# A transformer layer over prompt and sample tokens with attention and pooling

A Trainium2 kernel in Tile, and a series of changes to it. Each change is traced through the code, then its result is given.

The kernel streams weights from DRAM, splits weights and activations into high and low parts, and sums three TensorE products per tile in PSUM. While `project` issues the projections of one head pair, `tick` interleaves steps of the generators `prompt_steps` and `sample_steps`, paced by the counters in `clock`. Prompt attention adds a relative bias read from `fd` with a skew, and sample attention streams cached keys and values through three `kv` slots. A pooling mixer follows, and the feed-forward multiplies 2 by 2 blocks with seven products in the class `Winograd`. Tiles of one tag share slots, and the framework derives every semaphore from the tile accesses in code order.

## The inputs

The reference program's inputs, by name, type and shape:

~~~text
x_prompt: float32 [1, 512, 2048]
x_sample: float32 [8, 4, 2048]
cache_k: float32 [1, 8, 2048, 16, 64]
cache_v: float32 [1, 8, 2048, 16, 64]
state_pool: float32 [1, 8, 15, 1024]
rel_bias: float32 [32, 16]
norm_mix: float32 [1, 2048]
w_in: float32 [1, 2048, 4096]
w_pool: float32 [1, 4, 256, 256]
pool_scale: float32 [1, 1024]
w_out: float32 [1, 2048, 2048]
norm_ffn: float32 [1, 2048]
w_gate: float32 [1, 2048, 5632]
w_up: float32 [1, 2048, 5632]
w_down: float32 [1, 5632, 2048]
norm_final: float32 [2048]
~~~

## The kernel

This version passes the check below. Parts that the changes do not touch are left out, as marked.

~~~python
import math
from collections import deque
from contextlib import ExitStack
import numpy as np
import concourse.bass as bass
import concourse.tile as tile
from concourse import mybir
F32 = mybir.dt.float32
F32R = mybir.dt.float32r
AF = mybir.ActivationFunctionType
ALU = mybir.AluOpType
AX = mybir.AxisListType
PSUM = bass.MemoryType.PSUM
DRAM = bass.MemoryType.DRAM
P = 128
DM = 2048
KT = DM // P
SEQ = 512
DB, DT = 8, 4
NS = DB * DT
TOK = SEQ + NS
HALF = TOK // 2
H, DH = 16, 64
FF = 5632
NFF = FF // P
NB = 32
WC = 2048
EPS = 1e-6
NEG = -1.0e30
CONFIGS = ((128, 1), (512, 4), (2048, 16))
POOL_W = (2, 4, 8, 16)
PST = 15
KEYS = [i for i in range(WC - 512) if i % 16 < DT] + list(range(WC - 512, WC))
NK = len(KEYS)
NJ = NK // P
NL = NK + NS
HL = NL // 2
NK1 = HL - NS
PIECE = 2048
U_ORDER = [6, 7, 4, 5, 2, 3, 0, 1]
CHUNK = 12
F_ORDER = list(range(12)) + list(range(22, 34)) + list(range(12, 21)) + list(range(34, 37)) + [21] + list(range(37, 44))
def bucket(d):
    if d < NB // 2:
        return max(d, 0)
    v = np.log(np.float32(d) / np.float32(NB // 2)) / np.float32(math.log(WC / (NB // 2))) * np.float32(NB // 2)
    return min(NB // 2 + int(v), NB - 1)
def mult(d):
    return sum(1 for w, s in CONFIGS if 0 <= d <= w and d % s == 0)
def split12(x):
    m, e = np.frexp(np.float64(x))
    hi = np.ldexp(np.round(m * 4096) / 4096, e)
    return np.float32(hi), np.float32(np.float64(x) - hi)
# ... lines 54 to 96 left out
class Stream:
    def __init__(self, nc, pool, units, width, ahead_dma, ahead_prep, held):
        self.nc, self.pool, self.units, self.width = nc, pool, units, width
        self.ahead_dma, self.ahead_prep, self.held = ahead_dma, ahead_prep, held
        self.nd = self.nh = self.np = self.nu = 0
        self.lead = 1
        self.raw, self.parts = {}, {}
    def load(self, upto):
        while self.nd < min(len(self.units), upto):
            ap = self.units[self.nd]
            t = self.pool.tile([P, self.width, P], F32, tag="raw", name="raw", bufs=self.ahead_dma)
            self.nc.sync.dma_start(t[:, :ap.shape[1]], ap)
            self.raw[self.nd] = (t, ap.shape[1])
            self.nd += 1
    def prep(self, upto):
# ... lines 112 to 114 left out
        while self.np < upto:
            while self.nh < min(len(self.units), self.np + 1 + self.lead):
                self.load(self.nh + 1)
                t, n = self.raw.pop(self.nh)
                hi = self.pool.tile([P, self.width, P], F32R, tag="whi", name="whi", bufs=bufs)
# ... lines 120 to 123 left out
            lo = self.pool.tile([P, self.width, P], F32R, tag="wlo", name="wlo", bufs=bufs - 1)
# ... lines 125 to 127 left out
    def next(self):
        self.prep(self.nu + 1 + self.ahead_prep)
        self.load(self.np + self.ahead_dma)
        return self.take()
    def take(self):
        r = self.parts.pop(self.nu)
        self.nu += 1
        return r
def program(ctx, tc, a):
    nc = tc.nc
    ctx.enter_context(tc.manual_schedule())
    def pool(name, side="left", **k):
        return tc.tile_pool(name=name, bufs=1, side=side, **k)
    cst = ctx.enter_context(pool("cst"))
    dr = ctx.enter_context(tc.tile_pool(name="dr", bufs=1, space=DRAM))
    pacc = ctx.enter_context(tc.tile_pool(name="pacc", bufs=1, space=PSUM))
    dma = nc.sync.dma_start
    gains = cst.tile([P, 3, KT], F32, name="gains")
    nc.scalar.dma_start(gains, a["gains"])
    ident = cst.tile([P, P], F32, name="ident")
    nc.scalar.dma_start(ident, a["ident"])
    ones = cst.tile([P, 1], F32, name="ones")
    nc.gpsimd.memset(ones, 1.0 / DM)
    fd = dr.tile([H, 640], F32, name="fd")
    mixd = [dr.tile([P, TOK], F32, name=f"mixd{i}") for i in range(KT)]
    x1d = [dr.tile([P, TOK], F32, name=f"x1d{i}") for i in range(KT)]
    def two(t):
        return t.rearrange("p (a b) -> p a b", a=2)
    def acc_tile():
        return pacc.tile([P, 2, 512], F32, tag="acc", name="acc", bufs=2)
    def mm3(acc, wh, wl, xh, xl, i, kt, start, stop):
        for h in range(2):
            c = slice(h * HALF, (h + 1) * HALF)
            o = acc[:, h, :HALF]
            nc.tensor.matmul(o, wh[:, i, :], xh[:, kt, c], start=start, stop=False)
            nc.tensor.matmul(o, wh[:, i, :], xl[:, kt, c], start=False, stop=False)
            nc.tensor.matmul(o, wl[:, i, :], xh[:, kt, c], start=False, stop=stop)
    eps = cst.tile([P, 1], F32, name="eps")
    nc.gpsimd.memset(eps, EPS)
    first = cst.tile([P, 1], F32, name="first")
    nc.scalar.activation(first, eps, AF.Copy)
    def inv_rms_steps(pool, ssum, banks, out=None):
        n = ssum.shape[1]
        full = n // P
        cols = [k * P for k in range(full)] + ([n - P] if n % P else [])
        m = banks[0][:, :len(cols)]
        for k, c in enumerate(cols):
            nc.tensor.matmul(m[:, k:k + 1], ssum[:, c:c + P], ones[:, :1], start=True, stop=True)
        yield
        v, s, r = (pool.tile([P, len(cols)], F32, name=x, tag=x) for x in ("rv", "rs", "rr"))
        nc.scalar.activation(s, m, AF.Sqrt, bias=eps)
        nc.vector.tensor_scalar(v, m, EPS, None, op0=ALU.add)
        nc.vector.reciprocal(r, s)
        nc.vector.tensor_mul(s, r, r)
        nc.vector.scalar_tensor_tensor(s, s, -0.5, v, op0=ALU.mult, op1=ALU.mult)
        nc.vector.scalar_tensor_tensor(r, s, 1.5, r, op0=ALU.add, op1=ALU.mult)
        yield
        yield
        for k, c in enumerate(cols):
            f = k * P
            w = min(P, n - f)
            o = banks[1][:, f:f + w] if f + w <= 512 else banks[0][:, :w]
            nc.tensor.matmul(o, r[:, k:k + 1].to_broadcast([P, P]), ident[:, f - c:f - c + w], start=True, stop=True)
        yield
        if out is not None:
            nc.vector.tensor_copy(out[:, :512], banks[1])
            nc.vector.tensor_copy(out[:, 512:], banks[0][:, :n - 512])
    def inv_rms(*args):
        for _ in inv_rms_steps(*args):
            pass
    UW = 4
    NU = KT // UW
# ... lines 200 to 218 left out
    hH = hp_.tile([P, KT, TOK], F32R, name="hH")
    hL = hp_.tile([P, KT, TOK], F32R, name="hL")
    rinv = hp_.tile([P, TOK], F32, name="rinv")
    ep = pa.enter_context(pool("ep"))
    psx = ExitStack()
    pS = psx.enter_context(tc.tile_pool(name="pS", bufs=1, space=PSUM))
    qT, kT, vT, spl = {}, {}, {}, {}
    def q_out(hp, acc):
        qT[hp] = ep.tile([P, TOK], F32, name="qT", tag="tA")
        nc.vector.scalar_tensor_tensor(two(qT[hp]), acc[:, :, :HALF], DH ** -0.5, two(rinv), op0=ALU.mult, op1=ALU.mult)
    def k_out(hp, acc):
        kT[hp] = ep.tile([P, TOK], F32, name="kT", tag="tB")
        nc.vector.tensor_mul(two(kT[hp]), acc[:, :, :HALF], two(rinv))
        dma(a["k"][hp], kT[hp])
    def project(acc):
        for u in range(NU):
            wh, wl, _ = ws.next()
            for i in range(UW):
                kt = UW * u + i
                mm3(acc, wh, wl, hH, hL, i, kt, kt == 0, kt == KT - 1)
                yield
    accq, acck = acc_tile(), acc_tile()
    with pool("st", side="right") as sp:
        rb33 = sp.tile([NB + 1, H], F32, name="rb33")
        nc.gpsimd.memset(rb33, 1.0)
        nc.scalar.dma_start(rb33[:NB], a["rel_bias"])
        c33 = sp.tile([NB + 1, 640], F32, name="c33")
        nc.scalar.dma_start(c33, a["c33"])
        f_sb = ep.tile([H, 640], F32, name="f_sb", tag="pm")
        ssum = sp.tile([P, TOK], F32, name="ssum")
        xts = [None] * KT
        def load_x(lo, hi):
            for kt in range(lo, hi):
                xts[kt] = sp.tile([P, TOK], F32, name="xt", tag="xt", bufs=KT)
                dma(xts[kt], a["xT"][kt])
        def norm_step(kt):
            x = xts[kt]
            gcol = gains[:, 0, kt:kt + 1]
            nc.scalar.activation(hH[:, kt, :], x, AF.Copy, scale=gcol)
            nc.vector.scalar_tensor_tensor(hL[:, kt, :], x, gcol, hH[:, kt, :].bitcast(F32), op0=ALU.mult,
                                           op1=ALU.subtract)
        def square_step(kt):
            if kt == 0:
                nc.scalar.activation(ssum, xts[kt], AF.Square)
            else:
                sq = sp.tile([P, TOK], F32, name="sq", tag="sq", bufs=2)
                nc.scalar.activation(sq, xts[kt], AF.Square)
                nc.vector.tensor_add(ssum, ssum, sq)
# ... lines 267 to 277 left out
        for u in range(NU):
            wq, wk = ws.take(), ws.take()
            for i in range(UW):
# ... lines 281 to 292 left out
                if kt == 8:
                    fps = pS.tile([P, 512], F32, tag="S", name="fps")
                    for h in range(2):
                        nc.tensor.matmul(fps[h * 32:h * 32 + H, :320], rb33, c33[:, 320 * h:320 * h + 320], start=True,
                                         stop=True)
                if kt == 10:
                    for h in range(2):
                        nc.vector.tensor_copy(f_sb[:, 320 * h:320 * h + 320], fps[h * 32:h * 32 + H, :320])
        ws.lead = 1
        dma(fd, f_sb)
        accv = pS.tile([P, 2, 512], F32, tag="samp", name="accv")
        racc = [pS.tile([P, 512], F32, tag=t, name="racc") for t in "ST"]
        rms = inv_rms_steps(sp, ssum, racc, rinv)
        for i, _ in enumerate(project(accv)):
            if i < 8:
                square_step(8 + i)
            elif i < 14:
                next(rms, None)
            elif i == 14:
                q_out(0, accq)
# ... lines 313 to 317 left out
    for g in range(4):
        for kh in range(2):
            for bl in range(4):
                pieces.append((a["ck0"] if kh == 0 else a["ck1"])[g, bl])
        for j in range(NJ):
            pieces.append(a["cv"][g, j])
    NBUF = 3
    loaded = deque()
    state = {"n": 0}
    rb4 = at.tile([P, H], F32, name="rb4")
    delta = at.tile([P, DT], F32, name="delta")
    bohR = at.tile([P, NL], F32R, name="bohR")
    browR = at.tile([16, NL], F32R, name="browR")
    selR = at.tile([16, P], F32R, name="selR")
    vmask = at.tile([P, 4, P], F32, name="vmask")
    sel64 = at.tile([P, 64], F32, name="sel64")
    btH = at.tile([P, 4, P], F32R, name="btH")
    btL = at.tile([P, 4, P], F32R, name="btL")
    qz = [at.tile([P, 2, 160], F32, name=f"qz{i}") for i in range(4)]
    qd = [at.tile([P, 2, 32], F32, name=f"qd{i}") for i in range(4)]
    kn = [at.tile([P, NS], F32, name=f"kn{i}") for i in range(4)]
    vn = [at.tile([P, P], F32, name=f"vn{i}") for i in range(4)]
    pt7 = at.tile([P, P], F32, name="pt7")
    rbH = at.tile([P, H], F32R, name="rbH")
    rbL = at.tile([P, H], F32R, name="rbL")
    kvp = [ra.enter_context(pool("kvp", side="right"))]
    def load_piece():
        n = state["n"]
        if n < len(pieces) and len(loaded) < NBUF:
            src = pieces[n]
            t = kvp[0].tile([P, PIECE], F32, tag="kv", name="kv", bufs=NBUF)
            w = src.shape[1] * src.shape[2]
            v = t[:, :w].rearrange("p (c k) -> p c k", c=src.shape[1])
            dma(v, src)
            loaded.append(v)
            state["n"] = n + 1
    for t in qz + qd + vn + [pt7]:
        nc.gpsimd.memset(t, 0.0)
    def setup_steps():
# ... lines 357 to 359 left out
        stage = kvp[0].tile([P, PIECE], F32, tag="kv", name="kv", bufs=NBUF)
# ... lines 361 to 370 left out
        nc.vector.tensor_sub(rbL, rb4, rbH.bitcast(F32))
        nc.scalar.activation(bohR, boh, AF.Copy)
        yield
        nc.scalar.activation(browR, brow, AF.Copy)
        yield
        nc.scalar.activation(selR, sel, AF.Copy)
        for src, dst in ((rbH, btH), (rbL, btL)):
            for g in range(4):
                load_piece()
                for hpl in range(2):
                    for hl in range(2):
                        h = 4 * g + 2 * hpl + hl
                        o = dst[:, g, hpl * 64:hpl * 64 + 64].rearrange("p (b l t) -> p b l t", b=DB, l=2)[:, :, hl]
                        nc.vector.tensor_scalar(o, delta[:, None, :].to_broadcast([P, DB, DT]),
                                                src[:, h:h + 1].bitcast(F32), None, op0=ALU.mult)
                yield
    def v_out(hp, acc):
        vT[hp] = at.tile([P, TOK], F32, name="vT", tag="vT", bufs=2)
        nc.vector.tensor_mul(two(vT[hp]), acc[:, :, :HALF], two(rinv))
        dma(a["v"][hp], vT[hp])
    ths = {}
    def bias_load(hp):
        ths[hp] = []
        for s in range(2):
            t = at.tile([P, SEQ], F32, name="th", tag=f"th{s}")
            dma(t, bass.AP(tensor=fd.tensor, offset=fd.offset + (2 * hp + s) * 640, ap=[[1, P], [1, SEQ]]))
            ths[hp].append(t)
    bias_load(0)
    def spread(hp):
        q, k = qT.pop(hp), kT.pop(hp)
        p = hp % 4
        for hl in range(2):
            r = slice(64 * hl, 64 * hl + 64)
            qs = q[r, SEQ:].rearrange("p (h b t) -> p h b t", h=2, b=4)
            z = qz[p][r].rearrange("p h (b c) -> p h b c", b=4)[:, :, :, 4 * hl:4 * hl + 4]
            nc.vector.tensor_copy(z, qs)
            d = qd[p][r].rearrange("p h (b c) -> p h b c", b=4)[:, :, :, 4 * hl:4 * hl + 4]
            nc.vector.tensor_copy(d, qs)
        nc.vector.tensor_copy(kn[p], k[:, SEQ:])
        spl[hp] = q, k
    def prompt_steps(hp):
        v = vT.pop(hp)
        qk = spl.pop(hp)
        qh, kh, ql, kl = (at.tile([P, SEQ], F32R, name=n, tag=n) for n in ("qh", "kh", "ql", "kl"))
        tiles4 = lambda t: t.rearrange("p (a b) -> p a b", a=4)
        qr = tiles4(qk[0][:, :SEQ])[:, :, ::-1]
        nc.scalar.activation(tiles4(qh), qr, AF.Copy)
        yield
        nc.vector.tensor_sub(tiles4(ql), qr, tiles4(qh.bitcast(F32)))
        nc.scalar.activation(kh, qk[1][:, :SEQ], AF.Copy)
        yield
        nc.vector.tensor_sub(kl, qk[1][:, :SEQ], kh.bitcast(F32))
        th = ths.pop(hp)
        pt = pS.tile([P, 4, P], F32, tag="S", name="tps")
        for j in range(4):
            nc.tensor.transpose(pt[:, j], v[:, j * P:(j + 1) * P], ident)
        vtok = at.tile([P, 4, P], F32, name="vtok", tag="vtok")
        nc.vector.tensor_copy(vtok, pt)
        yield
        pt = pS.tile([P, 4, P], F32, tag="T", name="tps")
        nc.tensor.transpose(pt[:NS, 0], v[:, SEQ:], ident)
        nc.vector.tensor_copy(vn[hp % 4][:NS], pt[:NS, 0])
        yield
        ptt = [at.tile([P, 3, SEQ], F32, name="ptt", tag=f"ptt{s}") for s in range(2)]
        probs, sms = {}, {}
        def scores(i):
            w = (i + 1) * P
            c = slice(i * P, (i + 1) * P)
            ps = [pS.tile([P, 512], F32, tag=t, name="S") for t in "ST"]
            for k, (q, x) in enumerate(((qh, kh), (qh, kl), (ql, kh))):
                for s in range(2):
                    r = slice(64 * s, 64 * s + 64)
                    nc.tensor.matmul(ps[s][:, :w], q[r, c], x[r, :w], start=(k == 0), stop=(k == 2))
            for s in range(2):
                prob = at.tile([P, SEQ], F32, name="prob", tag="prob", bufs=4)
                sm = at.tile([P, 4], F32, name="sm", tag="sm", bufs=4)
# ... lines 447 to 451 left out
        def scaled(n):
            w = (n // 2 + 1) * P
            sm = sms.pop(n)
            nc.vector.reciprocal(sm[:, 3:4], sm[:, 2:3])
            nc.vector.tensor_scalar(probs[n][:, :w], probs[n][:, :w], sm[:, 3:4], None, op0=ALU.mult)
        def turned(n):
            i, s = divmod(n, 2)
            prob = probs.pop(n)
            pt = pS.tile([P, 4, P], F32, tag="ST"[s], name="tps")
            for j in range(i + 1):
                nc.tensor.transpose(pt[:, j], prob[:, j * P:(j + 1) * P], ident)
            m = min(i + 1, 3)
            nc.vector.tensor_copy(ptt[s][:, :m, i * P:(i + 1) * P], pt[:, :m])
            if i == 3:
                nc.scalar.activation(ptt[s][:, 1, :P], pt[:, 3], AF.Copy)
        for i in range(5):
            if i < 4:
# ... lines 469 to 476 left out
                    scaled(2 * i + s)
                    yield
            yield
        if hp + 1 < H // 2:
            bias_load(hp + 1)
        po = pS.tile([P, 512], F32, tag="S", name="O")
        for j in range(4):
            for s in range(2):
                rhs = ptt[s][:, j, j * P:] if j < 3 else ptt[s][:, 1, :P]
                nc.tensor.matmul(po[64 * s:64 * s + 64, j * P:], vtok[:, j, 64 * s:64 * s + 64], rhs,
                                 start=(j == 0), stop=(j == 3), skip_group_check=True)
            if j % 2:
                yield
        m = at.tile([P, SEQ], F32, name="mp", tag="mp")
        nc.vector.tensor_copy(tiles4(m), tiles4(po)[:, :, ::-1])
        dma(mixd[hp][:, :SEQ], m)
        yield
    def sample_steps(g):
        ps = pS.tile([P, 2, 512], F32, tag="samp", name="SS")
        par = [(2 * g + hpl) % 4 for hpl in range(2)]
        for kh in range(2):
            o = ps[:, kh, :HL]
            ks = slice(kh * HL, (kh + 1) * HL)
            nc.tensor.matmul(o, btH[:, g], bohR[:, ks], start=True, stop=False, skip_group_check=True)
            if kh:
                for c in range(4):
                    nc.tensor.matmul(ps[32 * c:32 * c + 32, 1, NK1:HL], qd[par[c // 2]][:, c % 2],
                                     kn[par[c // 2]], start=False, stop=False, skip_group_check=True)
            for bl in range(0, 4, 2):
                kvs = [loaded.popleft() for _ in range(2)]
                for b, kv in enumerate(kvs):
                    for c in range(4):
                        nc.tensor.matmul(ps[32 * c:32 * c + 32, kh, :kv.shape[2]],
                                         qz[par[c // 2]][:, c % 2, 32 * (bl + b):32 * (bl + b) + 32], kv[:, c],
                                         start=False, stop=False, skip_group_check=True)
                for _ in kvs:
                    load_piece()
                yield 2
            nc.tensor.matmul(o, btL[:, g], bohR[:, ks], start=False, stop=False, skip_group_check=True)
            nc.tensor.matmul(o, selR, browR[:, ks], start=False, stop=True, skip_group_check=True)
            yield
        yield
        sm = at.tile([P, 4], F32, name="sm", tag="sms", bufs=2)
        prob = at.tile([P, NL], F32, name="sprob", tag="sprob")
        nc.vector.tensor_reduce(sm[:, 0:1], ps[:, :, :HL], axis=AX.XY, op=ALU.max)
        nc.vector.tensor_scalar(sm[:, 1:2], sm[:, 0:1], -1.0, None, op0=ALU.mult)
        yield
        nc.scalar.activation(prob.rearrange("p (a b) -> p a b", a=2), ps[:, :, :HL], AF.Exp, bias=sm[:, 1:2],
                             accum_out=sm[:, 2:3])
        yield
        yield
        nc.vector.reciprocal(sm[:, 3:4], sm[:, 2:3])
        nc.vector.tensor_scalar(prob, prob, sm[:, 3:4], None, op0=ALU.mult)
        yield
        yield
        ptr = at.tile([P, NJ, P], F32, name="ptr", tag="ptr")
        for half in range(2):
            pt = pS.tile([P, 4, P], F32, tag="T", name="tps")
            for jj in range(4):
                j = 4 * half + jj
                if j < NJ:
                    nc.tensor.transpose(pt[:, jj], prob[:, j * P:(j + 1) * P], ident)
                else:
                    nc.tensor.transpose(pt[:NS, jj], prob[:, j * P:], ident)
            if half == 0:
                nc.vector.tensor_copy(ptr[:, :4], pt)
# ... lines 543 to 546 left out
        pot = pS.tile([P, 2, 512], F32, tag="samp", name="SO")
        po = pot[:, 0]
        for j in range(NJ + 1):
            kv = loaded.popleft() if j < NJ else None
            for c in range(4):
                l = (ptr[:, j] if j < NJ else pt7)[:, 32 * c:32 * c + 32]
                if j < NJ:
                    r = kv.rearrange("p c (b f) -> p c b f", b=DB)[:, c // 2, 4 * (c % 2):4 * (c % 2) + 4]
                else:
                    r = vn[par[c // 2]][:, None, :].to_broadcast([P, 4, P])
                nc.tensor.matmul(po[32 * c:32 * c + 32, :].rearrange("p (b f) -> p b f", b=4), l, r,
                                 start=(j == 0), stop=(j == NJ), skip_group_check=True)
            if j < NJ:
                load_piece()
            if j % 2:
                yield 2
        vm = at.tile([P, 4, P], F32, name="vm", tag="vm")
        yield
        nc.vector.tensor_mul(vm, po.rearrange("p (b f) -> p b f", b=4), vmask)
        for _ in range(3):
            yield
        for b in range(4):
            nc.tensor.matmul(pot[:, 1, :64], vm[:, b], sel64, start=(b == 0), stop=(b == 3))
        m = at.tile([P, 64], F32, name="ms", tag="ms")
        nc.vector.tensor_copy(m, pot[:, 1, :64])
        for hpl in range(2):
            dma(mixd[2 * g + hpl][:, SEQ:], m[:, 32 * hpl:32 * hpl + 32])
        yield
    zH, zL = {}, {}
    PAD = 16
    psc = ep.tile([P, 8], F32, name="psc")
    rcnt = ep.tile([P, 16], F32, name="rcnt")
    sts = {}
    def state_load(ft):
        sts[ft] = ep.tile([P, DB, PST], F32, name="st", tag="st")
        dma(sts[ft], a["state"][:, ft])
    def u_out(ft, acc):
        g, w = ft // 2, POOL_W[ft // 2]
        st = sts.pop(ft)
        u = ep.tile([P, PAD + TOK], F32, name="u", tag="tA")
        nc.gpsimd.memset(u[:, :PAD], 0.0)
# ... lines 588 to 590 left out
        uc = ep.tile([P, DB, PST + DT], F32, name="uc", tag="uc")
# ... lines 592 to 598 left out
        z = ep.tile([P, TOK], F32, name="z", tag="tB")
        cur, sh, lvl = u, 1, 0
        while sh < w:
            lo = PAD - (w - 2 * sh)
            nxt = ep.tile([P, PAD + SEQ], F32, name="ps", tag=f"ps{lvl % 2}")
# ... lines 604 to 612 left out
        while sh < w:
            lo = PST - (w - 2 * sh)
            nxt = ep.tile([P, DB, PST + DT], F32, name="ss", tag=f"ss{lvl % 2}")
# ... lines 616 to 620 left out
        if ft % 2 == 0:
            zH[g] = ep.tile([P, 2, TOK], F32R, name="zH", tag="zH")
            zL[g] = ep.tile([P, 2, TOK], F32R, name="zL", tag="zL")
# ... lines 624 to 626 left out
    def pool_load(g):
        wpp[g] = ep.tile([P, 2, 256], F32, name="wpr", tag="wpr")
        dma(wpp[g], a["w_pool"][:, g])
    def pool_weights(g):
        raw = wpp[g]
        wH = ep.tile([P, 2, 256], F32R, name="wpH", tag="wpH")
        wL = ep.tile([P, 2, 256], F32R, name="wpL", tag="wpL")
        nc.scalar.activation(wH, raw, AF.Copy)
        nc.vector.tensor_sub(wL, raw, wH.bitcast(F32))
        wpp[g] = (wH, wL)
    def pool_out(g, psum, done):
# ... lines 638 to 640 left out
        for n in range(2):
            m = ep.tile([P, TOK], F32, name="pm", tag="pm")
            for h in range(2):
                o = psum[0].tile([P, 512], F32, tag="ST"[h] if psum[1] == 1 else "T", name="pout", bufs=psum[1])[:, :HALF]
# ... lines 645 to 654 left out
    def run(gen, n=10 ** 6):
        r = 0
        for _ in range(n):
            r = next(gen, -1)
            if r == -1:
                return -1
        return r or 0
    def finish(queue):
        while queue:
            run(queue.pop())
    SPAN = 3 * KT
    S_FROM, S_TO = 2 * SPAN, 28 * KT
    S_STEPS, P_STEPS = 4 * 16, 36
    clock = {"d": SPAN, "s": 0, "p": 0}
    samples = deque()
    setup = setup_steps()
    prompt = []
    def tick(lo, hi):
        clock["d"] += 1
        d = clock["d"]
        if d < S_FROM and d % 3 == 0:
            run(setup, 1)
        if d == S_FROM:
            run(setup)
        while prompt and clock["p"] < (d - lo) * P_STEPS / (hi - lo):
            clock["p"] += 1
            if run(prompt[0], 1) < 0:
                prompt.pop()
        while samples and clock["s"] < (d - S_FROM) * S_STEPS / (S_TO - S_FROM):
            r = run(samples[0], 1)
            if r < 0:
                samples.popleft()
            elif r == 0:
                break
            clock["s"] += r
    for hp in range(8):
        for out in (q_out, k_out, v_out):
            acc = accv
            if hp:
                acc = acc_tile()
                for _ in project(acc):
                    tick(SPAN * hp, SPAN * hp + SPAN - 2)
            if hp or out is v_out:
                out(hp, acc)
        finish(prompt)
        clock["p"] = 0
        spread(hp)
        prompt.append(prompt_steps(hp))
# ... lines 703 to 708 left out
    def to_dram(kt, m):
        dma(mixd[kt], m)
    def mix_in(kt, t):
        nc.scalar.activation(mH[:, kt], t, AF.Copy)
        nc.vector.tensor_sub(mL[:, kt], t, mH[:, kt].bitcast(F32))
    staged = deque()
    def mix_load():
        if mixes:
            kt = mixes.popleft()
            t = mx.tile([P, TOK], F32, name="mst", tag="mt", bufs=5)
            dma(t, mixd[kt])
            staged.append((kt, t))
# ... lines 721 to 725 left out
    for n, ft in enumerate(u_order):
        if n == 6:
# ... lines 728 to 734 left out
            mH = mp.tile([P, KT, TOK], F32R, name="mH")
            mL = mp.tile([P, KT, TOK], F32R, name="mL")
            pp[:] = [pb.enter_context(tc.tile_pool(name="pw", bufs=1, space=PSUM)), 2]
# ... lines 738 to 757 left out
    HK = KT // 2
    B11, B21, T2, T1, T3, T4 = range(6)
    bH = bL = None
    HF = NFF // 2
    class Winograd:
        P1, P2, P6, P5, P7, P4, P3 = range(7)
        ORDER = (P2, P6, P5, P7, P1, P4, P3)
        def __init__(self, pairs, raw, ops, sums, out):
            self.pairs, self.raw, self.ops, self.sums, self.out = pairs, raw, ops, sums, out
            seq = [(0, self.P1)]
            for i in range(len(pairs)):
                for p in self.ORDER:
                    seq.append((i + 1, p) if p == self.P1 else (i, p))
            self.seq = [x for x in seq if x[0] < len(pairs)]
            self.np = self.nh = self.nl = 0
            self.q, self.s, self.parts, self.bank, self.cp = {}, {}, {}, {}, {}
            self.later = deque()
        def load(self, upto):
            while self.nl < min(upto, len(self.pairs)):
                i = self.nl
                for u in range(2):
                    for what in ("a11", "a12", "a21", "a22"):
                        self.load_unit(i, what, u)
                self.nl += 1
        def load_unit(self, i, what, u):
            if (i, what, u) in self.q:
                return
            pool, tag, bufs = self.raw[{(0, "a12"): "a11", (1, "a11"): "a12"}.get((i, what), what)]
            t = pool.tile([P, UW, P], F32, name=what, tag=tag, bufs=bufs)
            w, n0, n1 = self.pairs[i]
            k = (HK if what[2] == "2" else 0) + UW * u
            dma(t, w[n1 if what[1] == "2" else n0][:, k:k + UW, :])
            self.q[i, what, u] = t
        def prep(self, upto):
            upto = min(upto, 2 * len(self.seq))
            while self.np < upto:
                while self.nh < min(2 * len(self.seq), self.np + 2) and self.ready(self.nh):
                    self.high()
                x, hi = self.parts[self.np]
                lo = wpa.tile([P, UW, P], F32R, tag="wlo", name="wlo", bufs=4)
                nc.vector.tensor_sub(lo, x, hi.bitcast(F32))
                self.parts[self.np] = (hi, lo)
                self.np += 1
        def ready(self, n):
            (i, p), u = self.seq[n // 2], n % 2
            return p not in (self.P6, self.P7, self.P4) or i < self.nl
        def high(self):
            if True:
                (i, p), u = self.seq[self.nh // 2], self.nh % 2
                r = lambda what: self.q[i, what, u]
                new = lambda tag: self.sums.tile([P, UW, P], F32, name=tag, tag=tag, bufs=2)
                if p == self.P1:
                    x = r("a11")
                elif p == self.P2:
                    x = r("a12")
                elif p == self.P6:
                    s1, x = new("s1"), new("s2")
                    nc.vector.tensor_add(s1, r("a21"), r("a22"))
                    nc.vector.tensor_sub(x, s1, r("a11"))
                    self.s[i, 1, u], self.s[i, 2, u] = s1, x
                elif p == self.P5:
                    x = self.s.pop((i, 1, u))
                elif p == self.P7:
                    x = new("s3")
                    nc.vector.tensor_sub(x, r("a11"), r("a21"))
                    del self.q[i, "a21", u], self.q[i, "a11", u]
                elif p == self.P4:
                    x = self.q.pop((i, "a22", u))
                else:
                    x = new("s3")
                    nc.vector.tensor_sub(x, self.q.pop((i, "a12", u)), self.s.pop((i, 2, u)))
                hi = wpa.tile([P, UW, P], F32R, tag="whi", name="whi", bufs=5)
                nc.scalar.activation(hi, x, AF.Copy)
                self.parts[self.nh] = (x, hi)
                self.nh += 1
        def run(self, between=None):
            for n, (i, p) in enumerate(self.seq):
# ... lines 835 to 838 left out
                if start:
                    self.bank[i, name] = pC.tile([P, 512], F32, name=name, tag=name, bufs=2 if name == "X" else 1)
                o = self.bank[i, name][:, :HALF]
                bh, bl = self.ops(p)
                for u in range(2):
# ... lines 844 to 848 left out
                    for j in range(UW):
                        k = UW * u + j
                        first, last = start and k == 0, k == HK - 1
                        nc.tensor.matmul(o, wh[:, j], bh[:, k], start=first, stop=False, skip_group_check=True)
                        nc.tensor.matmul(o, wh[:, j], bl[:, k], start=False, stop=False, skip_group_check=True)
                        nc.tensor.matmul(o, wl[:, j], bh[:, k], start=False, stop=last, skip_group_check=True)
                if between:
                    between(n)
                self.out(self, i, p, o)
    fc = ExitStack()
    pC = None
    gd = [dr.tile([P, 2, TOK], F32, name=f"gd{i}") for i in range(HF)]
    pairs = [(a[w], p, p + HF) for p in range(HF) for w in ("w_gate", "w_up")]
# ... lines 862 to 864 left out
    def ff_out(wn, i, p, o):
        if p == wn.P1:
            cur[i] = (fp if i % 4 == 0 else mx).tile([P, 2, TOK], F32, name="gu", tag="h" if i % 2 == 0 else "t")
        r = cur[i]
        c = lambda x, y: r[:, x, y * HALF:(y + 1) * HALF]
        if p in (wn.P1, wn.P6, wn.P7):
            t = fp.tile([P, HALF], F32, name="cp", tag=f"cp{p}")
            nc.scalar.activation(t, o, AF.Copy)
            wn.cp[i, p] = t
        if p == wn.P2:
            nc.vector.tensor_add(c(0, 0), o, wn.cp.pop((i, wn.P1)))
        elif p == wn.P7:
            nc.vector.tensor_add(c(1, 1), wn.bank[i, "Z"][:, :HALF], wn.cp.pop((i, wn.P7)))
        elif p == wn.P4:
            nc.scalar.activation(c(1, 0), o, AF.Copy)
        elif p == wn.P3:
            nc.vector.tensor_add(c(0, 1), o, wn.cp.pop((i, wn.P6)))
            for n in range(2):
                wn.later.append(lambda n=n: nc.vector.tensor_mul(r[:, n], r[:, n], rinv2))
            if i % 2 == 0:
                wn.later.append(lambda: nc.scalar.activation(r, r, AF.Silu))
            else:
                g = cur.pop(i - 1)
                del cur[i]
                for n in range(2):
                    wn.later.append(lambda n=n: nc.vector.tensor_mul(g[:, n], g[:, n], r[:, n]))
                wn.later.append(lambda: dma(gd[i // 2], g))
    xs = {}
    nts = [nt for i in range(HK) for nt in (i, i + HK)]
    def load_x2(n):
        if n < KT:
            xs[n] = mx.tile([P, TOK], F32, name="xr", tag="mt", bufs=5)
            dma(xs[n], a["xT"][nts[n]])
    later = deque()
    def flush(n=10 ** 6):
        while later and n:
            later.popleft()()
            n -= 1
    wn = Winograd(pairs, raws, lambda p: ops[p], None, ff_out)
    load_x2(0)
    for n, nt in enumerate(nts):
# ... lines 906 to 921 left out
        if bH is None:
# ... lines 923 to 925 left out
            bH = [bp.tile([P, HK, HALF], F32R, name=f"bH{i}", tag=f"bH{i}") for i in range(6)]
            bL = [bp.tile([P, HK, HALF], F32R, name=f"bL{i}", tag=f"bL{i}") for i in range(6)]
            rinv2 = bp.tile([P, TOK], F32, name="rinv2")
            ssum2 = bp.tile([P, TOK], F32, name="ssum2")
        if n == KT - 1:
            wn.prep(3)
        x1 = mx.tile([P, TOK], F32, name="x1", tag="mt", bufs=5)
        nc.vector.tensor_add(two(x1), acc[:, :, :HALF], two(xs.pop(n)))
        dma(x1d[nt], x1)
        if n % 2 == 0:
            h = mx.tile([P, 2, TOK], F32, name="h", tag="h")
        later.append(lambda n=n, nt=nt, h=h, x1=x1:
                     nc.scalar.activation(h[:, n % 2], x1, AF.Copy, scale=gains[:, 1, nt:nt + 1]))
        def square(n=n, x1=x1):
            if n == 0:
                nc.scalar.activation(ssum2, x1, AF.Square)
            else:
                sq = mx.tile([P, TOK], F32, name="sq2", tag="mt", bufs=5)
                nc.scalar.activation(sq, x1, AF.Square)
                later.append(lambda: nc.vector.tensor_add(ssum2, ssum2, sq))
        later.append(square)
        if n % 2:
            t = mx.tile([P, 4, HALF], F32, name="t", tag="t")
# ... lines 949 to 963 left out
    pC = fc.enter_context(tc.tile_pool(name="pC", bufs=1, space=PSUM))
# ... lines 965 to 968 left out
    b22H = fp.tile([P, HK, HALF], F32R, name="b22H")
    b22L = fp.tile([P, HK, HALF], F32R, name="b22L")
# ... lines 971 to 975 left out
    def between(n):
# ... lines 977 to 983 left out
        if 1 <= n < 5:
            for k in (2 * n - 2, 2 * n - 1):
                b22[k] = mx.tile([P, HALF], F32, name="b22", tag="mt", bufs=5)
# ... lines 987 to 996 left out
    def load_g(ci):
# ... lines 998 to 1000 left out
        def split():
            f, t, (gH, gL) = staged.popleft()
            nc.scalar.activation(gH[:, f], t, AF.Copy)
            return lambda: nc.vector.tensor_sub(gL[:, f], t, gH[:, f].bitcast(F32))
        low = None
        for f in range(n):
            if f % UW == 0:
                b = 3 * (ci % 2) + f // UW
                groups.append(tuple(bp.tile([P, UW, TOK], F32R, name=f"g{x}{b}", tag=f"b{x}{b}") for x in "HL"))
            t = mx.tile([P, TOK], F32, name="gst", tag="mt", bufs=5)
# ... lines 1011 to 1026 left out
    def between1(n):
        between(n)
        if n == N1 - 2:
            ws2.load(4)
        if n >= N1 - 8:
            run(g0, 1)
# ... lines 1033 to 1036 left out
    pac2 = ctx.enter_context(tc.tile_pool(name="pac2", bufs=1, space=PSUM))
    x2 = fq.tile([P, KT, TOK], F32, name="x2")
    ssum3 = fq.tile([P, TOK], F32, name="ssum3")
    flip = [0]
    def acc4():
        flip[0] ^= 1
        if flip[0]:
            return pac2.tile([P, 2, 512], F32, tag="acc2", name="acc2", bufs=2)
        return acc_tile()
    lastw, lastr = {}, {}
    def last_load(nt):
        if nt < KT:
            lastr[nt] = wpa.tile([P, UW, P], F32, tag="raw", name="raw", bufs=4)
            dma(lastr[nt], a["w_down"][nt][:, chunks[-1][0]:, :])
    def last_high(nt):
        if nt < KT:
            if nt % 4 == 0:
                b = (1, 2, 4, 5)[nt // 4]
                lastw[nt // 4] = [bp.tile([P, 17, P], F32R, name=f"w{x}{b}", tag=f"b{x}{b}") for x in "HL"]
            nc.scalar.activation(lastw[nt // 4][0][:, nt % 4 * UW:(nt % 4 + 1) * UW], lastr[nt], AF.Copy)
    def last_low(nt):
        if nt < KT:
            h, l = (x[:, nt % 4 * UW:(nt % 4 + 1) * UW] for x in lastw[nt // 4])
            nc.vector.tensor_sub(l, lastr.pop(nt), h.bitcast(F32))
# ... lines 1061 to 1088 left out
    def scaled(rinv3, h, nt, n):
        o = x2[:, nt:nt + n, h * HALF:(h + 1) * HALF]
        nc.vector.tensor_mul(o, o, rinv3[:, None, :].to_broadcast([P, n, HALF]))
        dma(a["y"][nt:nt + n, :, h * HALF:(h + 1) * HALF].rearrange("n p c -> p n c"), o)
    for h in range(2):
        c = slice(h * HALF, (h + 1) * HALF)
        for nt in range(KT):
# ... lines 1096 to 1112 left out
            else:
                sq = fq.tile([P, HALF], F32, name="sq3", tag="sq3", bufs=2)
# ... lines 1115 to 1126 left out
def kernel(**inputs):
# ... lines 1128 to 1131 left out
    def tiles(w):
        k, n = w.shape
        return con(w.reshape(k // P, P, n // P, P).transpose(2, 1, 0, 3))
# ... lines 1135 to 1156 left out
    a = {n: nc.dram_tensor(n, v.shape, mybir.dt.from_np(v.dtype), kind="ExternalInput").ap() for n, v in ins.items()}
    for n, s in outs.items():
        a[n] = nc.dram_tensor(n, s, F32, kind="ExternalOutput").ap()
# ... lines 1160 to 1171 left out
~~~

## The check

Each version is built for the chip and then run in the instruction-level simulator with its race detector on. The run must end, and the outputs must be finite and agree with the reference within bounds. A version can fail by a data race (a PSUM bank conflict among them), a semaphore race, a deadlock, NaN or inf, wrong values, a read of memory that it has not written, or a refusal by the build. The simulator fills memory that was never written with NaN and refuses most reads of bytes that still belong to an earlier tile. Tile gives a tile its slot at its first write; tiles of one tag take their slots in the order in which the code first writes them, while other ready work may be reordered; a deadlock over slots is found when the kernel is built.

## Change 1, to the kernel above

~~~diff
--- before.py
+++ after.py
@@ -874,9 +874,10 @@
         if p == wn.P2:
             nc.vector.tensor_add(c(0, 0), o, wn.cp.pop((i, wn.P1)))
         elif p == wn.P7:
-            nc.vector.tensor_add(c(1, 1), wn.bank[i, "Z"][:, :HALF], wn.cp.pop((i, wn.P7)))
+            nc.vector.scalar_tensor_tensor(c(1, 1), wn.bank[i, "Z"][:, :HALF], -1.0, wn.cp.pop((i, wn.P7)),
+                                           op0=ALU.mult, op1=ALU.subtract)
         elif p == wn.P4:
-            nc.scalar.activation(c(1, 0), o, AF.Copy)
+            nc.scalar.activation(c(1, 0), o, AF.Copy, scale=-1.0)
         elif p == wn.P3:
             nc.vector.tensor_add(c(0, 1), o, wn.cp.pop((i, wn.P6)))
             for n in range(2):
~~~

The change makes `ff_out` write `c(1, 1)` as minus bank `Z` minus the `P7` copy, and `c(1, 0)` as the `P4` result scaled by -1.0. Two things are to be checked: whether bank `Z` plus the `P7` copy is the negative of the lower-right block when `c(1, 1)` is written, and whether `o` at `P4` is the negative of the block that `c(1, 0)` must hold.

`scalar_tensor_tensor` computes (in0 op0 scalar) op1 in1; `norm_step` uses it so for `x` times `gcol` minus `hH`. The new `P7` line is bank `Z` times -1.0 minus the `P7` copy, the exact negative of the sum that `tensor_add` wrote. The diff leaves `high()`, the operands and the matmuls of `run` alone, so `Z` and the copy hold what they held in the kernel above. That kernel passes with the plain sum, so the sum is the lower-right block itself, and `c(1, 1)` now holds its negative.

At `P4` the bank behind `o` is also filled as in the kernel above, where a plain copy of it is `c(1, 0)`. With `scale=-1.0` this block is negated too.

Nothing later cancels the signs. Gate (even `i`) and up (odd `i`) are both negated in their second feature tile, and Silu is not odd: silu(-g) times -u is g·u·sigmoid(-g), where g·u·sigmoid(g) is needed. Half of the feature tiles in `gd` are wrong, and they feed `y` through `w_down`.

Verdict: it gives wrong values.

Result: the version gave wrong values.

~~~text
output 0 (1, 512, 2048): relative error 3.475e-01 (under 2e-2 is asked for); farthest at (0, 136, 576): 0.8536426424980164 for -0.9070585370063782
output 1 (8, 4, 2048): relative error 3.485e-01 (under 2e-2 is asked for); farthest at (4, 3, 1637): 1.8155593872070312 for 0.3184874951839447
output 2 (1, 1, 512, 16, 64): relative error 4.494e-07 (under 2e-2 is asked for); farthest at (0, 0, 209, 12, 19): 1.865710735321045 for 1.865707516670227
output 3 (1, 1, 512, 16, 64): relative error 4.517e-07 (under 2e-2 is asked for); farthest at (0, 0, 312, 10, 20): 2.3611059188842773 for 2.361102819442749
output 4 (1, 1, 15, 1024): relative error 4.465e-07 (under 2e-2 is asked for); farthest at (0, 0, 6, 339): -2.0045058727264404 for -2.0045034885406494
[cut]
~~~

## Change 2, to the kernel above

This one passes the check and is taken as given; a later change starts from it.

~~~diff
--- before.py
+++ after.py
@@ -148,7 +148,7 @@
     nc.scalar.dma_start(ident, a["ident"])
     ones = cst.tile([P, 1], F32, name="ones")
     nc.gpsimd.memset(ones, 1.0 / DM)
-    fd = dr.tile([H, 640], F32, name="fd")
+    fd = [dr.tile([2, P, 640], F32, name=f"fd{i}") for i in range(H // 2)]
     mixd = [dr.tile([P, TOK], F32, name=f"mixd{i}") for i in range(KT)]
     x1d = [dr.tile([P, TOK], F32, name=f"x1d{i}") for i in range(KT)]
     def two(t):
@@ -247,6 +247,8 @@
         f_sb = ep.tile([H, 640], F32, name="f_sb", tag="pm")
         ssum = sp.tile([P, TOK], F32, name="ssum")
         xts = [None] * KT
+        def bias_rows(hp):
+            dma(fd[hp], f_sb[2 * hp:2 * hp + 2, None, :].to_broadcast([2, P, 640]))
         def load_x(lo, hi):
             for kt in range(lo, hi):
                 xts[kt] = sp.tile([P, TOK], F32, name="xt", tag="xt", bufs=KT)
@@ -299,7 +301,8 @@
                     for h in range(2):
                         nc.vector.tensor_copy(f_sb[:, 320 * h:320 * h + 320], fps[h * 32:h * 32 + H, :320])
         ws.lead = 1
-        dma(fd, f_sb)
+        for hp in range(2):
+            bias_rows(hp)
         accv = pS.tile([P, 2, 512], F32, tag="samp", name="accv")
         racc = [pS.tile([P, 512], F32, tag=t, name="racc") for t in "ST"]
         rms = inv_rms_steps(sp, ssum, racc, rinv)
@@ -393,7 +396,7 @@
         ths[hp] = []
         for s in range(2):
             t = at.tile([P, SEQ], F32, name="th", tag=f"th{s}")
-            dma(t, bass.AP(tensor=fd.tensor, offset=fd.offset + (2 * hp + s) * 640, ap=[[1, P], [1, SEQ]]))
+            dma(t, bass.AP(tensor=fd[hp].tensor, offset=fd[hp].offset + s * P * 640 + 127, ap=[[639, P], [1, SEQ]]))
             ths[hp].append(t)
     bias_load(0)
     def spread(hp):
@@ -412,11 +415,9 @@
         v = vT.pop(hp)
         qk = spl.pop(hp)
         qh, kh, ql, kl = (at.tile([P, SEQ], F32R, name=n, tag=n) for n in ("qh", "kh", "ql", "kl"))
-        tiles4 = lambda t: t.rearrange("p (a b) -> p a b", a=4)
-        qr = tiles4(qk[0][:, :SEQ])[:, :, ::-1]
-        nc.scalar.activation(tiles4(qh), qr, AF.Copy)
-        yield
-        nc.vector.tensor_sub(tiles4(ql), qr, tiles4(qh.bitcast(F32)))
+        nc.scalar.activation(qh, qk[0][:, :SEQ], AF.Copy)
+        yield
+        nc.vector.tensor_sub(ql, qk[0][:, :SEQ], qh.bitcast(F32))
         nc.scalar.activation(kh, qk[1][:, :SEQ], AF.Copy)
         yield
         nc.vector.tensor_sub(kl, qk[1][:, :SEQ], kh.bitcast(F32))
@@ -477,6 +478,8 @@
                     scaled(2 * i + s)
                     yield
             yield
+            if i == 3 and hp + 2 < H // 2:
+                bias_rows(hp + 2)
         if hp + 1 < H // 2:
             bias_load(hp + 1)
         po = pS.tile([P, 512], F32, tag="S", name="O")
@@ -488,7 +491,7 @@
             if j % 2:
                 yield
         m = at.tile([P, SEQ], F32, name="mp", tag="mp")
-        nc.vector.tensor_copy(tiles4(m), tiles4(po)[:, :, ::-1])
+        nc.vector.tensor_copy(m, po)
         dma(mixd[hp][:, :SEQ], m)
         yield
     def sample_steps(g):
@@ -502,16 +505,14 @@
                 for c in range(4):
                     nc.tensor.matmul(ps[32 * c:32 * c + 32, 1, NK1:HL], qd[par[c // 2]][:, c % 2],
                                      kn[par[c // 2]], start=False, stop=False, skip_group_check=True)
-            for bl in range(0, 4, 2):
-                kvs = [loaded.popleft() for _ in range(2)]
-                for b, kv in enumerate(kvs):
-                    for c in range(4):
-                        nc.tensor.matmul(ps[32 * c:32 * c + 32, kh, :kv.shape[2]],
-                                         qz[par[c // 2]][:, c % 2, 32 * (bl + b):32 * (bl + b) + 32], kv[:, c],
-                                         start=False, stop=False, skip_group_check=True)
-                for _ in kvs:
-                    load_piece()
-                yield 2
+            for bl in range(4):
+                kv = loaded.popleft()
+                for c in range(4):
+                    nc.tensor.matmul(ps[32 * c:32 * c + 32, kh, :kv.shape[2]],
+                                     qz[par[c // 2]][:, c % 2, 32 * bl:32 * bl + 32], kv[:, c],
+                                     start=False, stop=False, skip_group_check=True)
+                load_piece()
+                yield 1
             nc.tensor.matmul(o, btL[:, g], bohR[:, ks], start=False, stop=False, skip_group_check=True)
             nc.tensor.matmul(o, selR, browR[:, ks], start=False, stop=True, skip_group_check=True)
             yield
@@ -558,8 +559,7 @@
                                  start=(j == 0), stop=(j == NJ), skip_group_check=True)
             if j < NJ:
                 load_piece()
-            if j % 2:
-                yield 2
+            yield 1
         vm = at.tile([P, 4, P], F32, name="vm", tag="vm")
         yield
         nc.vector.tensor_mul(vm, po.rearrange("p (b f) -> p b f", b=4), vmask)
@@ -686,7 +686,7 @@
                 samples.popleft()
             elif r == 0:
                 break
-            clock["s"] += r
+            clock["s"] += 1
     for hp in range(8):
         for out in (q_out, k_out, v_out):
             acc = accv
~~~

## Change 3, on top of change 2

~~~diff
--- before.py
+++ after.py
@@ -148,7 +148,7 @@
     nc.scalar.dma_start(ident, a["ident"])
     ones = cst.tile([P, 1], F32, name="ones")
     nc.gpsimd.memset(ones, 1.0 / DM)
-    fd = [dr.tile([2, P, 640], F32, name=f"fd{i}") for i in range(H // 2)]
+    fd = dr.tile([H, 640], F32, name="fd")
     mixd = [dr.tile([P, TOK], F32, name=f"mixd{i}") for i in range(KT)]
     x1d = [dr.tile([P, TOK], F32, name=f"x1d{i}") for i in range(KT)]
     def two(t):
@@ -301,8 +301,7 @@
                     for h in range(2):
                         nc.vector.tensor_copy(f_sb[:, 320 * h:320 * h + 320], fps[h * 32:h * 32 + H, :320])
         ws.lead = 1
-        for hp in range(2):
-            bias_rows(hp)
+        dma(fd, f_sb)
         accv = pS.tile([P, 2, 512], F32, tag="samp", name="accv")
         racc = [pS.tile([P, 512], F32, tag=t, name="racc") for t in "ST"]
         rms = inv_rms_steps(sp, ssum, racc, rinv)
@@ -396,7 +395,7 @@
         ths[hp] = []
         for s in range(2):
             t = at.tile([P, SEQ], F32, name="th", tag=f"th{s}")
-            dma(t, bass.AP(tensor=fd[hp].tensor, offset=fd[hp].offset + s * P * 640 + 127, ap=[[639, P], [1, SEQ]]))
+            dma(t, bass.AP(tensor=fd.tensor, offset=fd.offset + (2 * hp + s) * 640, ap=[[1, P], [1, SEQ]]))
             ths[hp].append(t)
     bias_load(0)
     def spread(hp):
@@ -415,9 +414,11 @@
         v = vT.pop(hp)
         qk = spl.pop(hp)
         qh, kh, ql, kl = (at.tile([P, SEQ], F32R, name=n, tag=n) for n in ("qh", "kh", "ql", "kl"))
-        nc.scalar.activation(qh, qk[0][:, :SEQ], AF.Copy)
-        yield
-        nc.vector.tensor_sub(ql, qk[0][:, :SEQ], qh.bitcast(F32))
+        tiles4 = lambda t: t.rearrange("p (a b) -> p a b", a=4)
+        qr = tiles4(qk[0][:, :SEQ])[:, :, ::-1]
+        nc.scalar.activation(tiles4(qh), qr, AF.Copy)
+        yield
+        nc.vector.tensor_sub(tiles4(ql), qr, tiles4(qh.bitcast(F32)))
         nc.scalar.activation(kh, qk[1][:, :SEQ], AF.Copy)
         yield
         nc.vector.tensor_sub(kl, qk[1][:, :SEQ], kh.bitcast(F32))
@@ -478,8 +479,6 @@
                     scaled(2 * i + s)
                     yield
             yield
-            if i == 3 and hp + 2 < H // 2:
-                bias_rows(hp + 2)
         if hp + 1 < H // 2:
             bias_load(hp + 1)
         po = pS.tile([P, 512], F32, tag="S", name="O")
@@ -491,7 +490,7 @@
             if j % 2:
                 yield
         m = at.tile([P, SEQ], F32, name="mp", tag="mp")
-        nc.vector.tensor_copy(m, po)
+        nc.vector.tensor_copy(tiles4(m), tiles4(po)[:, :, ::-1])
         dma(mixd[hp][:, :SEQ], m)
         yield
     def sample_steps(g):
~~~

The change returns `fd` to one `[H, 640]` tile with reversed query rows, keeping the single-step sample loops and leaving `bias_rows` defined. Two things are to be checked: whether the `[1, P]` read of `fd` agrees with the reversal in `qr` and its undoing in `m`, and whether nothing still calls `bias_rows`, whose `fd[hp]` presumes a list of tiles.

Partition p of `th` reads row 2hp + s of `fd` from column p to p + 511, at most 638 of 640, after `dma(fd, f_sb)` has written all rows. `qr` reverses each block of 128 queries, so partition p of block i holds query 128i + 127 - p. For key x, p + x is 128i + 127 minus the distance from query to key, so within a block the skewed value depends on distance alone. `ql` subtracts `qh` from the same `qr`. `scaled` works per row, and `turned` transposes with `ident`, so the columns of `po` keep the reversed order. `tiles4(po)[:, :, ::-1]` restores it block by block in `m`.

The version it starts from calls `bias_rows` in two places: under `for hp in range(2):` and under `if i == 3 and hp + 2 < H // 2:`. The diff deletes both. The original kernel has no such name and builds, so no other line calls it. A function body is evaluated only when called, so `fd[hp]` is never indexed and no transfer is issued from it.

Verdict: it passes the check.

Result: the version passed the check.

## Change 4, to the kernel above

~~~diff
--- before.py
+++ after.py
@@ -558,8 +558,7 @@
                                  start=(j == 0), stop=(j == NJ), skip_group_check=True)
             if j < NJ:
                 load_piece()
-            if j % 2:
-                yield 2
+            yield 1
         vm = at.tile([P, 4, P], F32, name="vm", tag="vm")
         yield
         nc.vector.tensor_mul(vm, po.rearrange("p (b f) -> p b f", b=4), vmask)
~~~

The change makes the value loop of `sample_steps` yield 1 after every `j` instead of 2 after every odd `j`. Two things are to be checked: whether `vn[par[c // 2]]` holds the current sample's heads when the `j == NJ` matmuls are issued, and whether the accumulation in `po` stays undisturbed in its `samp` slot by work issued at the added yields.

`KEYS` has 384 + 512 = 896 entries, so `NJ` is 7 and the loop runs j = 0 to 7. A group counts 8 in its score loop and now eight times 1 here, 16 in all, a quarter of `S_STEPS`. When a group is exhausted `run` returns -1, which `clock["s"] += r` adds, so group g starts at count 15g, as before. The step with j = 7 starts at count 15g + 15; in the kernel above it ran together with j = 6 at count 15g + 14. The zero yields before it are unchanged, so no tick issues it earlier, while `vn` is written under `clock["p"]`, which the change does not touch. Count 15g + 15 is allowed from about d = 82.5g + 179, and the zero yields before it cost at most a tick each. The next writer of these `vn` tiles, `prompt_steps(2g + 4)`, is resumed from d = 96g + 241.

`po` is one bank of the two-bank `samp` slot. Work at the added yields goes to tags `S` and `T` or to `acc`, which are other banks. The Trainium skill, page "PSUM — Partial Sum Buffer", says a starting matmul clears only its bank and quadrants; each `c` owns one quadrant. `tick` resumes only `samples[0]`, so no other group takes the slot meanwhile.

Verdict: it passes the check.

Result: the version passed the check.
